# A change to a kernel

A Trainium2 kernel in raw Bass. Each change is traced through the code before it is run; then its result is given, and at the end why.

## The inputs

From the reference program:

~~~python
D_MODEL = 1024
BATCH = 1
SEQ = 2048
DEPTH = 2
N_META = 16
N_MIXERS = 2
N_CONV_LAYERS = (DEPTH + 1) // 2
N_GLA_LAYERS = DEPTH // 2
DN_ALPHA = (2 * DEPTH) ** 0.25
DN_BETA = (8 * DEPTH) ** -0.25
LN_EPS = 1e-5
RMS_EPS = 1e-6
CONV_CH = D_MODEL
CONV_TAPS = 31
CONV_IN = 3 * CONV_CH
GLA_HEADS = 4
GLA_DK = D_MODEL // 2
GLA_DV = D_MODEL
GLA_HK = GLA_DK // GLA_HEADS
GLA_HV = GLA_DV // GLA_HEADS
GLA_GATE_RANK = 16
GLA_TAU = 16.0
GLA_CHUNK = 64
GLA_IN = 2 * GLA_DK + 2 * GLA_DV + GLA_GATE_RANK
DEPTH_2 = 1
D_MIX = D_MODEL
D_ATTN = D_MIX // 2
D_POOL = D_MIX - D_ATTN
HEAD_DIM = 64
N_Q_HEADS = D_ATTN // HEAD_DIM
N_KV_HEADS = 2
Q_PER_KV = N_Q_HEADS // N_KV_HEADS
D_KV = N_KV_HEADS * HEAD_DIM
WINDOW = 128
BLOCK = 128
N_BUCKETS = 32
MAX_DISTANCE = 128
POOL_WINDOWS = (2, 4, 8, 16)
N_POOL_GROUPS = len(POOL_WINDOWS)
POOL_GROUP = D_POOL // N_POOL_GROUPS
D_IN = 2 * D_ATTN + 2 * D_KV + 2 * D_POOL
EPS = 1e-6
NEG = -1e30
_drawn_inputs = setup_inputs
def setup_inputs(seed=0):
    out = dict(first_inputs(seed))
    for name, value in second_inputs(seed + 1).items():
        if name != "x":
            out[name + "_2"] = value
    return out
def setup_inputs(seed=0):
    import zlib
    import numpy as np
    out = dict(_drawn_inputs(seed))
    spreads = {}
    factors = {'conv_b_in': 8.0,
     'conv_b_dw': 8.0,
     'conv_norm_g': 8.0,
     'conv_norm_b': 8.0,
     'conv_b_out': 2.975,
     'gla_b_a': 8.0,
     'gla_norm_g': 8.0,
     'attn_sink_2': 8.0}
    for name, (base, spread) in spreads.items():
        noise = np.random.default_rng([zlib.crc32(name.encode()), seed]).standard_normal(out[name].shape)
        drawn = base * np.exp(spread * noise) if base else spread * noise
        out[name] = __import__('jax').numpy.asarray(drawn.astype(out[name].dtype))
    for name, factor in factors.items():
        out[name] = (out[name] * factor).astype(out[name].dtype)
    return out
~~~

## The kernel

This version passes the check below. Parts that the changes do not touch are left out, as marked.

~~~python
from contextlib import ExitStack
import numpy as np
import concourse.bass as bass
from concourse import mybir
F32 = mybir.dt.float32
F16 = mybir.dt.float16
ACT = mybir.ActivationFunctionType
ALU = mybir.AluOpType
P = 128
D = 1024
KT = D // P
SEQ = 2048
META = 16
L = META + SEQ
# ... lines 15 to 20 left out
WS = 256.0
TW = [416, 416, 416, 408, 408]
TO = [sum(TW[:t]) for t in range(len(TW))]
# ... lines 24 to 26 left out
class Mem:
# ... lines 28 to 34 left out
    def sb(self, name, shape, dt=F32):
        return self.ctx.enter_context(self.nc.sbuf_tensor(f"{self.stage}_{name}", shape, dt))
    def ps(self, name, shape, dt=F32):
        return self.ctx.enter_context(self.nc.psum_tensor(f"{self.stage}_{name}", shape, dt))
# ... lines 39 to 41 left out
class Ahead:
    def __init__(self, nc):
        self.nc, self.sem, self.count = nc, nc.alloc_semaphore(name="loaded_ahead"), 0
        self.half = nc.alloc_semaphore(name="half_loaded_ahead")
# ... lines 46 to 52 left out
def three_pass(nc, out, w_hi, w_lo, x_hi, x_lo, first, last):
    nc.tensor.matmul(out, w_hi, x_hi, start=first, stop=False)
    nc.tensor.matmul(out, w_hi, x_lo, start=False, stop=False)
    return nc.tensor.matmul(out, w_lo, x_hi, start=False, stop=last)
# ... lines 57 to 59 left out
        G, A, Z = 0, 1, 2
# ... lines 61 to 87 left out
        s_prm, s_ps = m.sem("prm_loaded"), m.sem("prm_scaled")
# ... lines 89 to 181 left out
                def gate(j, t):
                    i, w = j * NTT + t, TW[t]
                    act.wait_ge(s_mm[G], i + 1)
                    if i >= 2:
                        act.wait_ge(s_glu, i - 1)
                    nc.scalar.activation(sig[:, i % 2, 0:w], bank(j, t, G), ACT.Tanh, scale=0.5 / WS,
                                         bias=col(j, PRM_BG)).then_inc(s_th, 1)
                    act.wait_ge(s_th, i + 1)
                    nc.scalar.activation(sig[:, i % 2, 0:w], sig[:, i % 2, 0:w], ACT.Copy, scale=0.5, bias=0.5).then_inc(s_sig, 1)
# ... lines 191 to 356 left out
                def gated(j, t):
                    i, w = j * NTT + t, TW[t]
                    dve.wait_ge(s_mm[A], i + 1)
                    dve.wait_ge(s_sig, i + 1)
                    if t == 0 and j >= 2:
                        dve.wait_ge(s_tap, 2 * (j - 1) * DVE_TAPS)
                        dve.wait_ge(s_init, 2 * (j - 1))
                        dve.wait_ge(s_base, 2 * (j - 1))
                        dve.wait_ge(s_ring, slot(2 * j - 3, 8) + 1)
                        dve.wait_ge(s_first, j - 1)
                    nc.vector.scalar_tensor_tensor(
                        out=glu[:, j % 2, HALO + TO[t]:HALO + TO[t] + w], in0=bank(j, t, A), scalar=col(j, PRM_BA),
                        in1=sig[:, i % 2, 0:w], op0=ALU.add, op1=ALU.mult).then_inc(s_glu, 1)
# ... lines 370 to 417 left out
        self.T, self.u = T, u
# ... lines 419 to 433 left out
GROUP = 4 * P
# ... lines 435 to 452 left out
def group_f32(M, k, T, start=None):
# ... lines 454 to 456 left out
def group_split(M, k, T, first=0, n=None, start=None):
# ... lines 458 to 467 left out
def conv_out(nc, ahead, next_loads, rows_in, vecs, rows_out, norm_prm, gate_z, M, H_hi, H_lo):
    g_dram, b_dram, bias_dram = vecs
    with ExitStack() as ctx:
# ... lines 471 to 480 left out
        CG = 4
# ... lines 482 to 495 left out
        part = m.sb("group_sums", [P, 2, GROUP])
# ... lines 497 to 519 left out
        s_sd, s_rs, s_nm, s_u, s_g, s_h = (m.sem("std_done"), m.sem("rstd_done"), m.sem("neg_mean_rstd_done"), m.sem("normalized"),
                                           m.sem("times_g"), m.sem("h_done"))
# ... lines 522 to 539 left out
        def c_half(T, k, lo, first=0, n=None):
# ... lines 541 to 552 left out
        with nc.Block() as block:
# ... lines 554 to 606 left out
                def gate(T, k):
                    n, w = T * KT + k, GROUPS[T][1]
                    pool.wait_ge(c_sl, n + 1)
                    pool.wait_ge(c_sz[n % R], 16 * (n // R) + 16)
                    nc.gpsimd.tensor_tensor(sl[:, n % R, 0:w], sl[:, n % R, 0:w], sz[:, n % R, 0:w], ALU.mult).then_inc(c_m, 1)
# ... lines 612 to 615 left out
                def gated(T, ks):
                    for i, k in enumerate(ks):
                        gate(T, k)
                        if i:
                            low(T, ks[i - 1])
                    if len(ks):
                        low(T, ks[-1])
# ... lines 623 to 674 left out
                def gated(T, ks):
                    for i, k in enumerate(ks):
                        if i == 0:
                            silu(T, k)
                        if i + 1 < len(ks):
                            silu(T, ks[i + 1])
                        high(T, k)
# ... lines 682 to 717 left out
            def _(pe):
                def group_sums(T):
# ... lines 720 to 728 left out
                    for k in range(KT):
                        pe.wait_ge(c_sq, T * KT + k + 1)
                        mm = nc.tensor.matmul(of_group(spread_of(T), k), ones[:, :], c_square(T, k), start=(k < CG), stop=(k >= CG))
# ... lines 732 to 740 left out
                def transposes(s):
                    n = n_of(s)
                    for h in range(2):
# ... lines 744 to 750 left out
                        for q in range(4):
                            c = (4 * h + q) * P
                            mm = nc.tensor.transpose(pt[h][:, q * P:q * P + n], tile(s)[:, c:c + P], ident[0:n, 0:n])
# ... lines 754 to 758 left out
                for s in range(NS + 2):
                    if s < NS:
# ... lines 761 to 764 left out
                        for h in range(2):
                            if s >= 2:
                                pe.wait_ge(s_t, 2 * (s - 2) + h + 1)
                            for k in range(KT):
# ... lines 769 to 772 left out
                                mm = three_pass(nc, po[s % 2][h][0:n, :], c_half(T, k, 0, at, n), c_half(T, k, 1, at, n),
# ... lines 774 to 857 left out
def gla_out(nc, ahead, next_loads, rows_in, vecs, rows_out, pre_g, gain, M, H_hi, H_lo):
    g_dram, b_dram = vecs
    with ExitStack() as ctx:
# ... lines 861 to 874 left out
        s_wh, s_wl, s_gl, s_gs = m.sem("w_hi_done"), m.sem("w_lo_done"), m.sem("gain_loaded"), m.sem("gain_scaled")
# ... lines 876 to 880 left out
        s_u, s_g, s_h = m.sem("normalized"), m.sem("times_g"), m.sem("h_done")
# ... lines 882 to 900 left out
        with nc.Block() as block:
# ... lines 902 to 982 left out
            def _(pe):
                def transposes(s):
                    for h in range(2):
# ... lines 986 to 988 left out
                        for q in range(4):
                            c = (4 * h + q) * P
                            mm = nc.tensor.transpose(pt[s % 2][h][:, q * P:(q + 1) * P], hn[:, s % 2, c:c + P], ident[:, :])
                        mm.then_inc(s_tr, 1)
                for s in range(NR + 2):
                    if s < NR:
                        for h in range(2):
                            if s >= 2:
                                pe.wait_ge(s_t, 2 * (s - 2) + h + 1)
                            for k in range(KT):
# ... lines 999 to 1001 left out
                                mm = three_pass(nc, po[s % 2][h][:, :], x_hi, x_lo, w_hi[:, k, half(h)], w_lo[:, k, half(h)],
# ... lines 1003 to 1064 left out
DV = D // GH
# ... lines 1066 to 1090 left out
def gla_mix(nc, ahead, next_w, w_heads, w_gate, M, H_hi, H_lo):
    with ExitStack() as ctx:
# ... lines 1093 to 1115 left out
        og = m.sb("gated", [P, DV])
# ... lines 1117 to 1135 left out
        s_g, s_bm = m.sem("log_sigmoid"), m.sem("decay_rel")
# ... lines 1137 to 1144 left out
        s_sq, s_l2, s_rst, s_og = m.sem("o_squares"), m.sem("o_log"), m.sem("o_rstd"), m.sem("gated")
        s_ot, s_hi, s_lo = m.sem("oT_psum"), m.sem("mixed_hi"), m.sem("mixed_lo")
# ... lines 1147 to 1183 left out
        def mixed(hd, c, n):
            T, u = (c - 1) // 4, (c - 1) % 4
            c0, w = group_cols(T) if c else (0, META)
            tiles = M.bitcast(F16).rearrange("p (k l) -> p k l", l=2 * L)
            rows = tiles[:, 2 * hd:2 * hd + 2, :]
            first_col = 2 * c0 + (u * P if c else 0)
            return rows[:, :, first_col:first_col + n], rows[:, :, first_col + w:first_col + w + n]
# ... lines 1191 to 1200 left out
        with nc.Block() as block:
# ... lines 1202 to 1267 left out
            def _(act):
# ... lines 1269 to 1294 left out
                def gate(hd, G):
                    g, w = hd * NG + G, (META if G == 0 else GROUP)
                    x, l = xg[:, 0:w], lg[:, 0:w]
                    act.wait_ge(s_lg, g + 1)
                    if (v := past(g)) is not None:
                        act.wait_ge(s_k1, v)
                    if (v := past(Q(hd, max(G - 1, 0)))) is not None:
                        act.wait_ge(s_q1, v)
                    nc.scalar.activation(x, p_lg[:, 0:w], ACT.Identity, bias=wg[:, 4 * P:4 * P + 1]).then_inc(s_x, 1)
                    act.wait_ge(s_x, g + 1)
                    nc.scalar.activation(l, x, ACT.Abs).then_inc(s_ab, 1)
                    act.wait_ge(s_ab, g + 1)
                    nc.scalar.activation(l, l, ACT.Exp, scale=-1.0).then_inc(s_e, 1)
                    act.wait_ge(s_e, g + 1)
                    nc.scalar.activation(l, l, ACT.Ln, bias=one).then_inc(s_ln, 1)
                    act.wait_ge(s_bm, g + 1)
                    if G:
                        nc.scalar.activation(l, x, ACT.Exp, scale=1.0 / TAU).then_inc(s_eq, 1)
                        act.wait_ge(s_eq, Q(hd, G))
                    nc.scalar.activation(x, x, ACT.Exp, scale=-1.0 / TAU).then_inc(s_ek, 1)
                    act.wait_ge(s_sd, SD(hd, G))
                    if (v := past(chunks_done(*before_it(hd, G)))) is not None:
                        act.wait_ge(s_S, v)
                        act.wait_ge(s_kv, KV(*before_it(hd, G)))
                    for lo, hi in ((0, NSM),) if G else ((OR, OR + 1), (OL, OL + 1)):
                        i = nc.scalar.activation(decays(G)[:, lo:hi], smd[:, lo:hi], ACT.Exp, scale=1.0 / TAU)
                    i.then_inc(s_se, 1)
# ... lines 1322 to 1337 left out
                def store_hi(hd, c, n):
                    act.wait_ge(s_ot, ROW(hd, c))
                    hi = mixed(hd, c, n)[0]
                    nc.scalar.activation(hi, oT_bank(hd * NCH + c).rearrange("p (j n) -> p j n", j=2)[:, :, 0:n], ACT.Copy).then_inc(s_hi, 1)
# ... lines 1342 to 1367 left out
            def _(pe):
# ... lines 1369 to 1373 left out
                for G in range(NG):
# ... lines 1375 to 1378 left out
                    for k in range(KT):
                        mm = three_pass(nc, bank[:, 0:n], wa[0][:, k, :], wa[1][:, k, :], H_hi[:, k, tk], H_lo[:, k, tk],
                                        k == 0, k == KT - 1)
                    mm.then_inc(s_a1p, 1)
                def project(hd, G):
                    g, (tk, n) = hd * NG + G, tokens(G)
                    pe.wait_ge(s_wg, 16 * (hd + 1))
                    if G == 0:
                        pe.wait_ge(s_a1, NG)
                    if (v := past(g)) is not None:
                        pe.wait_ge(s_x, v)
                    if G == 0:
                        nc.tensor.matmul(p_lg[:, 0:n], wg[0:32, 0:P], a1m[:, :], start=True, stop=True).then_inc(s_lg, 1)
                    else:
                        nc.tensor.matmul(p_lg[:, 0:n], wg[:, (G - 1) * P:G * P], a1[:, :], start=True,
                                         stop=True).then_inc(s_lg, 1)
                    pe.wait_ge(s_wl, 2 + hd * PIECES + QK_PIECES)
                    both = (p_q, slice(0, DK), s_q1, s_q, past(Q(hd, G - 1))), (p_k, slice(DK, 2 * DK), s_k1, s_k, past(g))
                    for bank, cols, free, done, v in both if G else both[1:]:
                        if v is not None:
                            pe.wait_ge(free, v)
                        for k in range(KT):
                            mm = three_pass(nc, bank[:, 0:n], wqk[0][:, k, cols], wqk[1][:, k, cols], H_hi[:, k, tk],
                                            H_lo[:, k, tk], k == 0, k == KT - 1)
                        mm.then_inc(done, 1)
                def project_vr(hd, G, c, off, n, between=None):
# ... lines 1405 to 1412 left out
                    cols = slice(0, 2 * DV if c else DV)
                    for k in range(KT):
                        if k == KT // 2 and between:
                            between()
                        mm = three_pass(nc, p_vr[cc % 2][0:n, cols], H_hi[:, k, tk], H_lo[:, k, tk], wvr[0][:, k, cols],
                                        wvr[1][:, k, cols], k == 0, k == KT - 1)
                    mm.then_inc(s_vr, 1)
                def scores(hd, G, c, off, n):
# ... lines 1421 to 1426 left out
                    for I in range(n // bl if c else 0):
                        keys = kv[I][:, G % 2, (c - 1) % 4, :] if I else buf(k1, 1, G, w)[:, off:off + bl]
                        mm = nc.tensor.matmul(p_at[0:(I + 1) * bl, I * bl:(I + 1) * bl], keys,
# ... lines 1430 to 1433 left out
                def transpose_o(hd, c, n):
# ... lines 1435 to 1442 left out
                    for j in range(2):
                        mm = nc.tensor.transpose(oT_bank(cc)[:, j * P:j * P + n], og[0:n, j * P:(j + 1) * P], ident[0:n, 0:n])
# ... lines 1445 to 1483 left out
            def _(dve):
# ... lines 1485 to 1490 left out
                def split(hd, qs):
                    for q in qs:
                        hi, lo = piece(q)
# ... lines 1494 to 1498 left out
                def gate(hd, G):
# ... lines 1500 to 1531 left out
                    if G:
                        for I in (1, 2, 3):
                            mi = mids[:, :, I:I + 1].rearrange("p c a -> p (c a)")
                            nc.vector.tensor_tensor(view(OI[I], 4 * (I + 1)).rearrange("p (c j) -> p c j", c=4),
                                                    spread(mi, I + 1), mids[:, :, 0:I + 1], ALU.subtract).then_inc(s_sd, 1)
                    both = ((p_q, buf(q1, 0, G, w), l, (s_q, s_eq), Q(hd, G), DK ** -0.5 / WS, s_q1),
                            (p_k, buf(k1, 1, G, w), x, (s_k, s_ek), g + 1, 1.0 / WS, s_k1))
                    for psum, out, e, ready, count, scale, done in both if G else both[1:]:
# ... lines 1540 to 1545 left out
                        nc.vector.scalar_tensor_tensor(out=out, in0=psum[:, 0:w], scalar=scale, in1=e,
                                                       op0=ALU.mult, op1=ALU.mult).then_inc(done, 1)
                def store_lo(hd, c, n):
                    dve.wait_ge(s_hi, ROW(hd, c))
                    hi, lo = mixed(hd, c, n)
                    nc.vector.tensor_tensor(lo, oT_bank(hd * NCH + c).rearrange("p (j n) -> p j n", j=2)[:, :, 0:n], hi,
                                            ALU.subtract).then_inc(s_lo, 1)
# ... lines 1553 to 1571 left out
                def state(hd, G, c, off, n):
# ... lines 1573 to 1585 left out
                    nc.vector.scalar_tensor_tensor(out=og[0:n, :], in0=p_o[0:n, 0:DV], scalar=ss[0:n, 2:3],
                                                   in1=vr[0:n, cc % VSLOTS, DV:2 * DV], op0=ALU.mult,
                                                   op1=ALU.mult).then_inc(s_og, 1)
                for i, (before, R, V) in enumerate(slots()):
                    for group in before:
                        gate(*group)
                    if R:
                        rows(*R)
                        if i > LEAD:
                            hd, G, c, off, n = CHUNKS[i - LEAD - 1]
                            if c:
                                store_lo(hd, c, n)
# ... lines 1598 to 1602 left out
                store_lo(GH - 1, NCH - 1, P)
# ... lines 1604 to 1609 left out
WCOLS = KT * 2 * P
# ... lines 1611 to 1623 left out
def attn_first_loads(M, w_kv, w_tiles):
    half = [slice(h * (WCOLS // 2), (h + 1) * (WCOLS // 2)) for h in range(2)]
    return [(attn_slot(M, 2 * i + h), w[:, half[h]]) for i, w in enumerate((w_kv, w_tiles[0])) for h in range(2)]
def attn_mix(nc, ahead, next_w, w_tiles, onehot, rel_bias, sink, copies, M, H_hi, H_lo):
    with ExitStack() as ctx:
# ... lines 1629 to 1639 left out
        qT = m.sb("qT", [P, 2, GROUP])
        sg = m.sb("gate", [P, 2, GROUP])
        sb = m.sb("probs", [P, 3, 2, BAND + 1])
        pts = m.sb("probsT", [P, 2, 2, BAND])
        og = m.sb("gated", [P, GROUP])
# ... lines 1645 to 1650 left out
        p_q, p_g = m.ps("p_q", [P, 512]), m.ps("p_gate", [P, 512])
        p_s, p_t = m.ps("p_scores", [P, 2, 512]), m.ps("p_probsT", [P, 2, 512])
        p_ot = [m.ps(f"p_oT{b}", [P, 512]) for b in range(2)]
# ... lines 1654 to 1659 left out
        s_q, s_g, s_qe = m.sem("q_psum"), m.sem("gate_psum"), m.sem("qT_done")
        s_ge, s_gl, s_gs, s_sg = m.sem("gate_exp"), m.sem("gate_log"), m.sem("gate_sigmoid"), m.sem("gate_silu")
        s_og, s_hi, s_lo = m.sem("gated"), m.sem("mixed_hi"), m.sem("mixed_lo")
# ... lines 1663 to 1674 left out
        def mixed(g):
            first = (g // 4) * 2 * L + 2 * (META + g % 4 * GROUP)
            return [M.bitcast(F16)[:, first + o:first + o + GROUP] for o in (0, GROUP)]
        with nc.Block() as block:
            @block.sync
            def _(sp):
# ... lines 1681 to 1683 left out
                def load(p):
                    for h in range(2):
                        sp.wait_ge(s_wl, 2 * p + (h + 1))
                        cols = slice(h * (WCOLS // 2), (h + 1) * (WCOLS // 2))
                        sp.dma_start(wst[:, h, :], w_tiles[p, :, cols]).then_inc(s_w[h], 16)
# ... lines 1689 to 1699 left out
            def _(pool):
# ... lines 1701 to 1710 left out
                def store_lo(g):
                    hi, lo = mixed(g)
                    pool.wait_ge(s_hi, g + 1)
                    nc.gpsimd.tensor_tensor(lo, og[:, :], hi, ALU.subtract).then_inc(s_lo, 1)
                for U in range(NU + 4):
                    if 1 <= U <= NU:
                        divided(U - 1)
                    if U % 4 == 3 and U >= 7:
                        store_lo(U // 4 - 1)
            @block.scalar
            def _(act):
                nc.scalar.preload_act_table_set("natural_log_exp_and_others")
                def split(i, h, buf):
# ... lines 1724 to 1727 left out
                    nc.scalar.activation(set_piece(buf, h), staged(i, h), ACT.Copy, scale=WS).then_inc(s_wh, 1)
# ... lines 1729 to 1731 left out
                nc.scalar.activation(vec[:, :], p_s[0:HEADS, 0, :], ACT.Copy).then_inc(s_bs, 1)
                for h in range(2):
                    split(1, h, w[0])
                for T in range(NBLK // 4):
                    act.wait_ge(s_kp, T + 1)
                    nc.scalar.activation(kT[:, T * GROUP:(T + 1) * GROUP], (p_q, p_g)[T % 2][:, :], ACT.Copy,
                                         scale=1.0 / WS).then_inc(s_kT, 1)
                for T in range(NBLK // 4):
                    act.wait_ge(s_vp, T + 1)
                    nc.scalar.activation(v[:, 4 * T:4 * T + 4, :].rearrange("p t n -> p (t n)"), p_t[:, T % 2, :], ACT.Copy,
                                         scale=1.0 / WS).then_inc(s_v, 1)
                act.wait_ge(s_c, NCONST)
                def q_evac(g):
# ... lines 1745 to 1747 left out
                    nc.scalar.activation(qT[:, g % 2, :], p_q[:, :], ACT.Copy, scale=HD ** -0.5 / WS).then_inc(s_qe, 1)
                def gate(g):
                    par = g % 2
                    act.wait_ge(s_g, g + 1)
                    if g >= 2:
                        act.wait_ge(s_og, g - 1)
                    nc.scalar.activation(sg[:, par, :], p_g[:, :], ACT.Exp, scale=-1.0 / WS).then_inc(s_ge, 1)
                    act.wait_ge(s_ge, g + 1)
                    nc.scalar.activation(sg[:, par, :], sg[:, par, :], ACT.Ln, bias=one[:, :]).then_inc(s_gl, 1)
                    act.wait_ge(s_gl, g + 1)
                    nc.scalar.activation(sg[:, par, :], sg[:, par, :], ACT.Exp, scale=-1.0).then_inc(s_gs, 1)
                q_evac(0)
                def evac_probs(U):
# ... lines 1761 to 1764 left out
                    for h in range(2):
                        nc.scalar.activation(pts[:, U % 2, h, 0:nk * P], p_t[:, h, 0:nk * P], ACT.Copy).then_inc(s_pe, 1)
# ... lines 1767 to 1772 left out
                def store_hi(g):
                    act.wait_ge(s_og, g + 1)
                    nc.scalar.activation(mixed(g)[0], og[:, :], ACT.Copy).then_inc(s_hi, 1)
                for U in range(NU + 4):
# ... lines 1777 to 1779 left out
                    if U < NU:
# ... lines 1781 to 1785 left out
                        if n == 0 and p:
                            act.wait_ge(s_g, g)
# ... lines 1788 to 1790 left out
                        if u == 3:
                            gate(g)
                    if u == 3 and U >= 7:
                        store_hi(g - 1)
            @block.tensor
            def _(pe):
                tk = lambda T, n=GROUP, off=0: slice(META + T * GROUP + off, META + T * GROUP + off + n)
# ... lines 1798 to 1800 left out
                for T in range(NBLK // 4):
                    if T >= 2:
                        pe.wait_ge(s_kT, T - 1)
                    for k in range(KT):
                        mm = three_pass(nc, (p_q, p_g)[T % 2][:, :], wkv[0][:, 0, k, :], wkv[1][:, 0, k, :], H_hi[:, k, tk(T)],
                                        H_lo[:, k, tk(T)], k == 0, k == KT - 1)
                    mm.then_inc(s_kp, 1)
                for T in range(NBLK // 4):
                    if T >= 2:
                        pe.wait_ge(s_v, T - 1)
                    for u in range(4):
                        t = tk(T, P, u * P)
                        for k in range(KT):
                            mm = three_pass(nc, p_t[:, T % 2, u * P:(u + 1) * P], H_hi[:, k, t], H_lo[:, k, t],
                                            wkv[0][:, 1, k, :], wkv[1][:, 1, k, :], k == 0, k == KT - 1)
                    mm.then_inc(s_vp, 1)
                def project(p, g, T, part, ks):
                    bank, done = ((p_q, s_q), (p_g, s_g))[part]
                    if ks[0] == 0:
                        pe.wait_ge(s_wl, 2 * p + (3 + part))
                        if g == 0:
                            pe.wait_ge(s_kT, NBLK // 4)
                        else:
                            pe.wait_ge((s_qe, s_sg)[part], g)
                    for k in ks:
                        mm = three_pass(nc, bank[:, :], w[0][:, part, k, :], w[1][:, part, k, :], H_hi[:, k, tk(T)],
                                        H_lo[:, k, tk(T)], k == 0, k == KT - 1)
                    if ks[-1] == KT - 1:
                        mm.then_inc(done, 1)
                project(0, 0, 0, 0, range(KT))
                pe.wait_ge(s_c, NCONST)
                pe.wait_ge(s_v, NBLK // 4)
                def scores(U):
# ... lines 1834 to 1840 left out
                    for h in range(2):
                        r = slice(h * HD, (h + 1) * HD)
                        mm = nc.tensor.matmul(p_s[:, h, c0:c0 + nk * P], qT[r, g % 2, u * P:(u + 1) * P],
                                              kT[r, first * P:(first + nk) * P], start=True, stop=True)
                    mm.then_inc(s_s, 1)
                def probsT(U):
# ... lines 1847 to 1849 left out
                    for h in range(2):
                        for j in range(band(U % NBLK)[1]):
                            mm = nc.tensor.transpose(p_t[:, h, j * P:(j + 1) * P], sb[:, U % 3, h, j * P:(j + 1) * P], ident[:, :])
                    mm.then_inc(s_pt, 1)
                def outputs(U):
# ... lines 1855 to 1857 left out
                    if u == 0 and g >= 2:
                        pe.wait_ge(s_og, g - 1)
                    for j in range(nk):
                        for h in range(2):
                            r = slice(h * HD, (h + 1) * HD)
                            mm = nc.tensor.matmul(p_ot[g % 2][r, u * P:(u + 1) * P], v[:, first + j, r],
                                                  pts[:, U % 2, h, j * P:(j + 1) * P], start=(j == 0), stop=(j == nk - 1))
                    mm.then_inc(s_pv, 1)
                for U in range(NU + 3):
# ... lines 1867 to 1878 left out
                    if parts[0]:
                        project(*job, parts[0])
                    if 2 <= U < NU + 2:
                        probsT(U - 2)
                    if parts[1]:
                        project(*job, parts[1])
            @block.vector
            def _(dve):
                def split(i, h, hi, lo):
                    dve.wait_ge(s_wh, 2 * i + (h + 1))
                    nc.vector.scalar_tensor_tensor(out=set_piece(lo, h), in0=staged(i, h), scalar=WS, in1=set_piece(hi, h),
                                                   op0=ALU.mult, op1=ALU.subtract).then_inc(s_wl, 1)
# ... lines 1891 to 1901 left out
                def gate(g):
                    dve.wait_ge(s_gs, g + 1)
                    x = sg[:, g % 2, :]
                    nc.vector.scalar_tensor_tensor(out=x, in0=p_g[:, :], scalar=1.0 / WS, in1=x, op0=ALU.mult,
                                                   op1=ALU.mult).then_inc(s_sg, 1)
                def biased(U):
# ... lines 1908 to 1916 left out
                    nc.vector.scalar_tensor_tensor(out=sb[:, U % 3, :, 0:wd], in0=p_s[:, :, c0:c0 + wd], scalar=-1.0,
                                                   in1=bias[:, 2 * p:2 * p + 2, c0:c0 + wd], op0=ALU.mult,
                                                   op1=ALU.subtract).then_inc(s_ad, 1)
# ... lines 1920 to 1930 left out
                def gated(g):
                    dve.wait_ge(s_pv, 4 * g + 4)
                    dve.wait_ge(s_sg, g + 1)
                    if g:
                        dve.wait_ge(s_hi, g)
                        dve.wait_ge(s_lo, g)
                    nc.vector.tensor_tensor(og[:, :], p_ot[g % 2][:, :], sg[:, g % 2, :], ALU.mult).then_inc(s_og, 1)
                for U in range(NU + 4):
# ... lines 1939 to 1943 left out
                    if U < NU:
# ... lines 1945 to 1949 left out
                        if u == 3:
                            gate(g)
                    if u == 3 and U >= 7:
                        gated(g - 1)
def spread_rows(ap, n):
    d = [list(x) for x in ap.ap]
    return bass.AP(ap.tensor, ap.offset, d[:1] + [[0, n]] + d[1:])
WINDOWS = (2, 4, 8, 16)
MARGIN = 8
def edge_counts():
    out = []
    for w in WINDOWS:
        left, right = w // 2, w - 1 - w // 2
        out += [1.0 / (t + right + 1) for t in range(left)]
        out += [1.0 / (left + right + 1 - i) for i in range(1, right + 1)]
    return np.asarray(out, np.float32).reshape(1, -1)
def pool_mix(nc, ahead, next_w, w_pool_in, pool_w, pool_scale, edges, M, H_hi, H_lo):
    G = len(WINDOWS)
    NE = sum(w - 1 for w in WINDOWS)
    NT = SEQ // GROUP
    WIDE = SEQ + 2 * MARGIN
    with ExitStack() as ctx:
        m = Mem(nc, ctx, "pl")
        wst = m.sb("w_stage", [P, 2, WCOLS // 2])
        w = [m.sb("w_hi", [P, 2, KT, 2 * P], F16), m.sb("w_lo", [P, 2, KT, 2 * P], F16)]
# ... lines 1975 to 1981 stand in the diff
        one = m.sb("one", [P, 1])
        p_u = [m.ps(f"p_u{b}", [P, 512]) for b in range(2)]
        p_g = [m.ps(f"p_gate{b}", [P, 512]) for b in range(2)]
        p_y = [m.ps(f"p_y{b}", [P, 512]) for b in range(2)]
        s_w = [m.sem("w_loaded0"), m.sem("w_loaded1")]
        s_wh, s_wl = m.sem("w_hi_done"), m.sem("w_lo_done")
        s_in, s_c, s_ps = m.sem("small_loaded"), m.sem("constants"), m.sem("scale_done")
        s_u, s_ue, s_g = m.sem("u_psum"), m.sem("u_done"), m.sem("gate_psum")
        s_ge, s_gl, s_gs, s_sg = m.sem("gate_exp"), m.sem("gate_log"), m.sem("gate_sigmoid"), m.sem("gate_silu")
        s_y, s_og, s_hi, s_lo = m.sem("y_psum"), m.sem("gated"), m.sem("mixed_hi"), m.sem("mixed_lo")
        s_sum, s_d = m.sem("sums"), m.sem("pooled")
        SUMS = [sum(range(1, g + 1)) + g + 1 for g in range(G)]
        loaded = ahead.count
        def staged(g, h):
            return wst[:, h, :] if g else attn_slot(M, 4 + h)
        def set_piece(buf, g, h):
            return buf[:, g % 2, 4 * h:4 * h + 4, :].rearrange("p k n -> p (k n)")
        def mixed(g, T):
            t16 = M.bitcast(F16)
            first = 2 * ((QT + g) * L + META + T * GROUP)
            return [span(t16, first + o, GROUP) for o in (0, GROUP)]
        with nc.Block() as block:
            @block.sync
            def _(sp):
                sp.dma_start(pw[:, :, :], pool_w.rearrange("g c d -> c g d")).then_inc(s_in, 16)
                sp.dma_start(ps[:, :], pool_scale).then_inc(s_in, 16)
# ... lines 2008 to 2012 left out
                        sp.dma_start(wst[:, h, :], w_pool_in[g, :, h * (WCOLS // 2):(h + 1) * (WCOLS // 2)]).then_inc(s_w[h], 16)
                sp.wait_ge(s_g, NT * G)
                ahead.load(sp, w_out_room(H_hi), w_out_rows(next_w))
            @block.gpsimd
            def _(pool):
                nc.gpsimd.memset(one[:, :], 1.0).then_inc(s_c, 1)
                for side in (0, MARGIN + SEQ):
                    nc.gpsimd.memset(ub[:, :, side:side + MARGIN], 0.0).then_inc(s_c, 1)
            @block.scalar
            def _(act):
                nc.scalar.preload_act_table_set("natural_log_exp_and_others")
                def split(g):
                    for h in range(2):
                        if g == 0:
                            act.wait_ge(ahead.sem, loaded)
                        else:
                            act.wait_ge(s_w[h], 16 * g)
                        if g >= 2:
                            act.wait_ge(s_g, NT * (g - 1))
# ... lines 2032 to 2038 stand in the diff
                    b = g % 2
                    for T in range(NT):
                        i = NT * g + T
                        t = slice(T * GROUP, (T + 1) * GROUP)
                        if T == 1 and g + 1 < G:
                            split(g + 1)
                        act.wait_ge(s_u, i + 1)
                        if g >= 2 and T == 0:
# ... lines 2047 to 2052 stand in the diff
                        act.wait_ge(s_g, i + 1)
                        if g >= 2:
                            act.wait_ge(s_og, NT * (g - 2) + T + 1)
                        nc.scalar.activation(sg[:, b, t], p_g[T % 2][:, :], ACT.Exp, scale=-1.0 / WS).then_inc(s_ge, 1)
                        act.wait_ge(s_ge, i + 1)
# ... lines 2058 to 2088 stand in the diff
                    for h in range(2):
                        dve.wait_ge(s_wh, 2 * g + h + 1)
                        nc.vector.scalar_tensor_tensor(out=set_piece(w[1], g, h), in0=staged(g, h), scalar=WS,
                                                       in1=set_piece(w[0], g, h), op0=ALU.mult, op1=ALU.subtract).then_inc(s_wl, 1)
                split(0)
# ... lines 2094 to 2103 stand in the diff
                    if g:
                        dve.wait_ge(s_y, NT * g)
                    src, lo, hi = ub[:, b, :], 0, WIDE
                    bufs = [(sc, sa), (sa, sc)][b] if (g + 1) % 2 == 0 else [(sa, sc), (sc, sa)][b]
                    for lev in range(g + 1):
                        d0, d1 = (1, 0) if lev == 0 else (2 ** (lev - 1), 2 ** (lev - 1))
                        lo, hi = lo + d0, hi - d1
                        dst = bufs[lev % 2]
                        if done:
                            dve.wait_ge(s_sum, done)
                        nc.vector.tensor_tensor(dst[:, lo:hi], src[:, lo - d0:hi - d0], src[:, lo + d1:hi + d1],
# ... lines 2115 to 2120 stand in the diff
                    e0, e1 = MARGIN + left, MARGIN + SEQ - right
                    dve.wait_ge(s_sum, done)
                    for a, z, c in ((MARGIN, e0, col), (e1, MARGIN + SEQ, col + left)):
                        if z > a:
                            nc.vector.tensor_tensor(out[:, a:z], src[:, a:z], ed[:, c:c + (z - a)], ALU.mult).then_inc(s_sum, 1)
                            done += 1
                            dve.wait_ge(s_sum, done)
                            nc.vector.tensor_tensor(out[:, a:z], out[:, a:z], u[:, a:z], ALU.subtract).then_inc(s_sum, 1)
                            done += 1
                    col += win - 1
# ... lines 2131 to 2154 stand in the diff
        w_hi, w_lo = m.sb("w_hi", [P, KT, D], F16), m.sb("w_lo", [P, KT, D], F16)
        w_in = w_out_room(H_hi)
        loaded = ahead.count
        t = m.sb("rows", [P, 2, D])
        y = m.sb("y", [P, 2, D])
        g_bc = m.sb("g_bc", [P, D])
        ss = m.sb("stats", [P, 2, 4])
        eps = m.sb("eps", [P, 1])
        po = [[m.ps(f"out{b}{h}", [P, 512]) for h in range(2)] for b in range(2)]
        s_wh, s_wl = m.sem("w_hi_done"), m.sem("w_lo_done")
        s_v, s_c = m.sem("vector_loaded"), m.sem("constant")
        s_in = [m.sem("rows_loaded_even"), m.sem("rows_loaded_odd")]
        s_out = [m.sem("rows_stored_even"), m.sem("rows_stored_odd")]
        s_mm, s_sq, s_su, s_rt, s_rs = (m.sem("out_psum"), m.sem("squares"), m.sem("sum"), m.sem("rms"), m.sem("rrms"))
        s_y, s_r = m.sem("normed"), m.sem("rows_done")
        EPSS = RMS_EPS * WS * WS
        def rows(dram, i, first):
            return dram[first + i * P:first + (i + 1) * P, :] if isinstance(i, int) else dram[bass.ds(first + i * P, P), :]
        with nc.Block() as block:
            @block.sync
            def _(sp):
                sp.dma_start(g_bc[:, :], bass.AP(post_g.tensor, post_g.offset, [[0, P], [1, D]])).then_inc(s_v, 16)
                for i in range(2):
                    sp.dma_start(t[:, i, :], rows(rows_in, i, META)).then_inc(s_in[i], 16)
                def tile(i, b, j=0, last=False):
                    sp.wait_ge(s_r, i + 1)
                    sp.dma_start(rows(rows_out, i, 0), t[:, b, :]).then_inc(s_out[b], 16)
                    if not last:
                        sp.wait_ge(s_out[b], 16 * j + 16)
                        sp.dma_start(t[:, b, :], rows(rows_in, i + 2, META)).then_inc(s_in[b], 16)
# ... lines 2185 to 2202 left out
            def _(act):
                act.wait_ge(ahead.sem, loaded)
                for k in range(KT):
                    nc.scalar.activation(w_hi[:, k, :], w_in[:, k, :], ACT.Copy, scale=WS).then_inc(s_wh, 1)
# ... lines 2207 to 2218 left out
            def _(pe):
                def at(T, u):
                    i = 4 * T + u
                    if (v := past(2 * i - 2)) is not None:
                        pe.wait_ge(s_y, v)
                    for h in range(2):
                        for k in range(KT):
                            hi, lo = group_split(M, k, T, P * u, P)
                            cols = slice(h * 512, h * 512 + 512)
                            if isinstance(i, int) and i == 0 and h == 0:
                                pe.wait_ge(s_wl, k + 1)
                            mm = three_pass(nc, po[u % 2][h][:, :], hi, lo, w_hi[:, k, cols], w_lo[:, k, cols], k == 0,
                                            k == KT - 1)
                    mm.then_inc(s_mm, 1)
                for u in range(4):
                    at(0, u)
                with pe.Fori(1, SEQ // GROUP) as T:
# ... lines 2236 to 2238 left out
            def _(dve):
                for k in range(KT):
                    dve.wait_ge(s_wh, k + 1)
                    nc.vector.scalar_tensor_tensor(out=w_lo[:, k, :], in0=w_in[:, k, :], scalar=WS, in1=w_hi[:, k, :],
                                                   op0=ALU.mult, op1=ALU.subtract).then_inc(s_wl, 1)
                dve.wait_ge(s_v, 16)
                def tile(i, b, j):
# ... lines 2246 to 2252 left out
                    for h in range(2):
                        c = slice(h * 512, h * 512 + 512)
                        nc.vector.scalar_tensor_tensor(out=y[:, b, c], in0=po[b][h][:, :], scalar=ss[:, b, 3:4], in1=g_bc[:, c],
                                                       op0=ALU.mult, op1=ALU.mult).then_inc(s_y, 1)
                    dve.wait_ge(s_in[b], 16 * j + 16)
                    dve.wait_ge(s_y, 2 * i + 2)
                    nc.vector.tensor_tensor(t[:, b, :], t[:, b, :], y[:, b, :], ALU.add).then_inc(s_r, 1)
                body(dve, tile)
def program(nc, xT, x_rows, conv_w, conv_prm, norm_prm, conv_w_out, conv_b_out, ln_g, ln_b, gla_w, gla_w_a, gla_w_gate,
# ... lines 2262 to 2267 left out
    with ExitStack() as ctx:
        H_hi = ctx.enter_context(nc.sbuf_tensor("H_hi", [P, KT, L], F16))
        H_lo = ctx.enter_context(nc.sbuf_tensor("H_lo", [P, KT, L], F16))
        M = ctx.enter_context(nc.sbuf_tensor("mixed", [P, KT * L], F32))
        ahead = Ahead(nc)
        conv_mix(nc, ahead, conv_w_out, xT, conv_w, conv_prm, gate_z, H_hi, H_lo, M)
        conv_out(nc, ahead, gla_first_loads(M, gla_w, gla_w_a), x_rows, (ln_g[0:1], ln_b[0:1], conv_b_out), h1, norm_prm,
                 gate_z, M, H_hi, H_lo)
        gla_mix(nc, ahead, gla_w_out, gla_w, gla_w_gate, M, H_hi, H_lo)
        gla_out(nc, ahead, attn_first_loads(M, w_kv, w_attn), h1, (ln_g[1:2], ln_b[1:2]), h2, pre_g, gla_gain, M, H_hi, H_lo)
        attn_mix(nc, ahead, w_pool[0], w_attn, onehot, rel_bias, sink, copies, M, H_hi, H_lo)
        pool_mix(nc, ahead, w_out, w_pool, pool_w, pool_scale, edges, M, H_hi, H_lo)
        final_layer(nc, ahead, post_g, h2, out, M, H_hi)
# ... lines 2281 to 2290 left out
def layout(i):
# ... lines 2292 to 2297 left out
    part = lambda w, j, n: w[:, j * n:(j + 1) * n]
    gla_w = np.stack([np.concatenate([k_major(np.concatenate([part(q, j, DK), part(k, j, DK)], 1)),
                                      k_major(np.concatenate([part(v, j, DV), part(r, j, DV)], 1))], 1) for j in range(GH)])
# ... lines 2301 to 2303 left out
    for c in range(4):
        w_a[:, :, 32 * c:32 * c + rank] = k_major(a).reshape(P, KT, rank)
        for j in range(GH):
            w_gate[j, 32 * c:32 * c + rank, c * P:(c + 1) * P] = part(i["gla_w_a2"][0], j, DK)
# ... lines 2308 to 2313 left out
    return dict(
# ... lines 2315 to 2320 left out
        w_attn=np.stack([np.concatenate([k_major(part(wq[:, channels], p, P)), k_major(part(wg[:, channels], p, P))], 1)
# ... lines 2322 to 2325 left out
        w_pool=np.stack([k_major(np.concatenate([part(wu, g, P), part(wp, g, P)], 1)) for g in range(QT)]),
# ... lines 2327 to 2338 left out
~~~

## The check

Each version is built for the chip and then run in the instruction-level simulator with its race detector on. The run must end, and the outputs must be finite and agree with the reference within bounds. A version can fail by a data race, a semaphore race, a deadlock, NaN or inf, wrong values, a read of memory that it has not written, or a refusal by the build. The simulator fills memory that was never written with NaN and refuses most reads of bytes that still belong to an earlier tile. The race detector takes semaphore waits and drains, with what follows from them, as order. Queue order serves between TensorE's matmuls and transposes, except in the row-tile case below; on another engine it does not order a compute instruction's write after an earlier compute instruction's read, whatever the distance. It also counts as data races, when nothing orders them, two engines on one PSUM bank and 32-partition quadrant, reads included; two matmuls from different row tiles of one tiling mode into one bank and quadrant; and two Pool instructions in which different Q7 cores both read or both write the same 16 partitions, the cores being counted from each operand's start partition. A wait on an engine's compute instruction covers its earlier compute instructions. Most reads of SBUF or PSUM bytes last written under another tensor's name are refused, padding included.

## Change 1, to the kernel above

~~~diff
--- before.py
+++ after.py
@@ -1975,7 +1975,7 @@
         ub = m.sb("u", [P, 2, WIDE])
         sa, sc = m.sb("sums_a", [P, WIDE]), m.sb("sums_b", [P, WIDE])
         sg = m.sb("gate", [P, 2, SEQ])
-        og = m.sb("gated", [P, GROUP])
+        og = m.sb("gated", [P, 2, GROUP])
         pw = m.sb("pool_w", [P, G, P])
         ps = m.sb("pool_scale", [P, G])
         ed = m.sb("edges", [P, NE])
@@ -2032,7 +2032,7 @@
                         nc.scalar.activation(set_piece(w[0], g, h), staged(g, h), ACT.Copy, scale=WS).then_inc(s_wh, 1)
                 def store_hi(g, T):
                     act.wait_ge(s_og, NT * g + T + 1)
-                    nc.scalar.activation(mixed(g, T)[0], og[:, :], ACT.Copy).then_inc(s_hi, 1)
+                    nc.scalar.activation(mixed(g, T)[0], og[:, T % 2, :], ACT.Copy).then_inc(s_hi, 1)
                 split(0)
                 act.wait_ge(s_c, 3)
                 for g in range(G):
@@ -2047,6 +2047,8 @@
                             act.wait_ge(s_d, g - 1)
                         nc.scalar.activation(ub[:, b, MARGIN + T * GROUP:MARGIN + (T + 1) * GROUP], p_u[T % 2][:, :], ACT.Copy,
                                              scale=1.0 / WS).then_inc(s_ue, 1)
+                        if g:
+                            store_hi(g - 1, T)
                     for T in range(NT):
                         i = NT * g + T
                         t = slice(T * GROUP, (T + 1) * GROUP)
@@ -2058,31 +2060,39 @@
                         nc.scalar.activation(sg[:, b, t], sg[:, b, t], ACT.Ln, bias=one[:, :]).then_inc(s_gl, 1)
                         act.wait_ge(s_gl, i + 1)
                         nc.scalar.activation(sg[:, b, t], sg[:, b, t], ACT.Exp, scale=-1.0).then_inc(s_gs, 1)
-                    for T in range(NT):
-                        store_hi(g, T)
+                for T in range(NT):
+                    store_hi(G - 1, T)
             @block.tensor
             def _(pe):
                 pe.wait_ge(s_in, 48)
+                def project(g, T, part):
+                    banks, done, read = ((p_u, s_u, s_ue), (p_g, s_g, s_sg))[part]
+                    i, t = NT * g + T, slice(META + T * GROUP, META + (T + 1) * GROUP)
+                    if i >= 2:
+                        pe.wait_ge(read, i - 1)
+                    for k in range(KT):
+                        cols = slice(part * P, (part + 1) * P)
+                        mm = three_pass(nc, banks[T % 2][:, :], w[0][:, g % 2, k, cols], w[1][:, g % 2, k, cols],
+                                        H_hi[:, k, t], H_lo[:, k, t], k == 0, k == KT - 1)
+                    mm.then_inc(done, 1)
+                def pooled(g, T):
+                    i = NT * g + T
+                    pe.wait_ge(s_d, g + 1)
+                    if i >= 2:
+                        pe.wait_ge(s_og, i - 1)
+                    y = (sa, sc)[g % 2]
+                    nc.tensor.matmul(p_y[T % 2][:, :], pw[:, g, :], y[:, MARGIN + T * GROUP:MARGIN + (T + 1) * GROUP],
+                                     start=True, stop=True).then_inc(s_y, 1)
                 for g in range(G):
                     pe.wait_ge(s_wl, 2 * g + 2)
-                    for part, banks, done, read in ((0, p_u, s_u, s_ue), (1, p_g, s_g, s_sg)):
-                        for T in range(NT):
-                            i, t = NT * g + T, slice(META + T * GROUP, META + (T + 1) * GROUP)
-                            if i >= 2:
-                                pe.wait_ge(read, i - 1)
-                            for k in range(KT):
-                                cols = slice(part * P, (part + 1) * P)
-                                mm = three_pass(nc, banks[T % 2][:, :], w[0][:, g % 2, k, cols], w[1][:, g % 2, k, cols],
-                                                H_hi[:, k, t], H_lo[:, k, t], k == 0, k == KT - 1)
-                            mm.then_inc(done, 1)
                     for T in range(NT):
-                        i = NT * g + T
-                        pe.wait_ge(s_d, g + 1)
-                        if i >= 2:
-                            pe.wait_ge(s_og, i - 1)
-                        y = (sa, sc)[g % 2]
-                        nc.tensor.matmul(p_y[T % 2][:, :], pw[:, g, :], y[:, MARGIN + T * GROUP:MARGIN + (T + 1) * GROUP],
-                                         start=True, stop=True).then_inc(s_y, 1)
+                        project(g, T, 0)
+                        if g:
+                            pooled(g - 1, T)
+                    for T in range(NT):
+                        project(g, T, 1)
+                for T in range(NT):
+                    pooled(G - 1, T)
             @block.vector
             def _(dve):
                 def split(g):
@@ -2094,10 +2104,37 @@
                 dve.wait_ge(s_in, 48)
                 nc.vector.tensor_scalar(ps[:, :], ps[:, :], 1.0, None, ALU.mult).then_inc(s_ps, 1)
                 dve.wait_ge(s_c, 3)
+                def gate(g, T):
+                    i, t = NT * g + T, slice(T * GROUP, (T + 1) * GROUP)
+                    dve.wait_ge(s_gs, i + 1)
+                    nc.vector.scalar_tensor_tensor(out=sg[:, g % 2, t], in0=p_g[T % 2][:, :], scalar=1.0 / WS, in1=sg[:, g % 2, t],
+                                                   op0=ALU.mult, op1=ALU.mult).then_inc(s_sg, 1)
+                def gated(g, T):
+                    i, t = NT * g + T, slice(T * GROUP, (T + 1) * GROUP)
+                    dve.wait_ge(s_y, i + 1)
+                    dve.wait_ge(s_sg, i + 1)
+                    dve.wait_ge(s_ps, 1)
+                    if i >= 2:
+                        dve.wait_ge(s_hi, i - 1)
+                        dve.wait_ge(s_lo, i - 1)
+                    nc.vector.scalar_tensor_tensor(out=og[:, T % 2, :], in0=p_y[T % 2][:, :], scalar=ps[:, g:g + 1],
+                                                   in1=sg[:, g % 2, t], op0=ALU.mult, op1=ALU.mult).then_inc(s_og, 1)
+                def store_lo(g, T):
+                    hi, lo = mixed(g, T)
+                    dve.wait_ge(s_hi, NT * g + T + 1)
+                    nc.vector.tensor_tensor(lo, og[:, T % 2, :], hi, ALU.subtract).then_inc(s_lo, 1)
+                def mix(g):
+                    for T in range(NT):
+                        gated(g, T)
+                        if T:
+                            store_lo(g, T - 1)
+                    store_lo(g, NT - 1)
                 col = 0
                 done = 0
                 for g, win in enumerate(WINDOWS):
                     b, left, right = g % 2, win // 2, win - 1 - win // 2
+                    if g:
+                        mix(g - 1)
                     if g + 1 < G:
                         split(g + 1)
                     dve.wait_ge(s_ue, NT * (g + 1))
@@ -2115,6 +2152,8 @@
                                                 ALU.add).then_inc(s_sum, 1)
                         done += 1
                         src = dst
+                        if lev == min(g, 2):
+                            gate(g, 0)
                     y = (sa, sc)[b]
                     u = ub[:, b, :]
                     out = y
@@ -2131,24 +2170,9 @@
                     dve.wait_ge(s_sum, done)
                     nc.vector.scalar_tensor_tensor(out=out[:, e0:e1], in0=src[:, e0:e1], scalar=1.0 / win, in1=u[:, e0:e1],
                                                    op0=ALU.mult, op1=ALU.subtract).then_inc(s_d, 1)
-                    for T in range(NT):
-                        i, t = NT * g + T, slice(T * GROUP, (T + 1) * GROUP)
-                        dve.wait_ge(s_gs, i + 1)
-                        nc.vector.scalar_tensor_tensor(out=sg[:, b, t], in0=p_g[T % 2][:, :], scalar=1.0 / WS, in1=sg[:, b, t],
-                                                       op0=ALU.mult, op1=ALU.mult).then_inc(s_sg, 1)
-                    for T in range(NT):
-                        i, t = NT * g + T, slice(T * GROUP, (T + 1) * GROUP)
-                        dve.wait_ge(s_y, i + 1)
-                        dve.wait_ge(s_sg, i + 1)
-                        dve.wait_ge(s_ps, 1)
-                        if i:
-                            dve.wait_ge(s_hi, i)
-                            dve.wait_ge(s_lo, i)
-                        nc.vector.scalar_tensor_tensor(out=og[:, :], in0=p_y[T % 2][:, :], scalar=ps[:, g:g + 1],
-                                                       in1=sg[:, b, t], op0=ALU.mult, op1=ALU.mult).then_inc(s_og, 1)
-                        hi_, lo_ = mixed(g, T)
-                        dve.wait_ge(s_hi, i + 1)
-                        nc.vector.tensor_tensor(lo_, og[:, :], hi_, ALU.subtract).then_inc(s_lo, 1)
+                    for T in range(1, NT):
+                        gate(g, T)
+                mix(G - 1)
 def final_layer(nc, ahead, post_g, rows_in, rows_out, M, H_hi):
     with ExitStack() as ctx:
         m = Mem(nc, ctx, "fo")
~~~

### Trace

1. The diff, hunk by hunk.
   - `og` grows from [P, GROUP] to [P, 2, GROUP].
   - ACT `store_hi` reads `og[:, T % 2, :]`.
   - ACT: `store_hi(g - 1, T)` now follows each `ub` evacuation. The trailing one runs for G - 1.
   - PE: `project` and `pooled` become functions. `pooled(g - 1, T)` (`p_y`, `s_d`, `s_og`, `s_y`) interleaves with u projections (`p_u`), and gate projections (`p_g`) come last.
   - DVE: `gate`, `gated`, `store_lo` and `mix` are added. `mix(g - 1)` opens stage g.
   - DVE: `gate(g, 0)` sits inside the sum levels, `gate(g, 1..3)` follows `s_d`, and `mix(G - 1)` ends the stream.

2. Space. NT = 4, G = 4, GROUP = 512, L = 2064. `H_hi` and `H_lo` take 33024 B each and M takes 66048, in all 132096. Pool stage: `wst` 8192, two `w` 16384, `ub` 16512, `sa`+`sc` 16512, `sg` 16384, `og` 4096, `pw` 2048, `ps` 16, `ed` 26*4 = 104, `one` 4. That is 80252. The total is 212348 B. The Trainium skill's SBUF page gives 224 KiB less a 16 KiB descriptor scratch, i.e. about 208 KiB. The margin is about 480 B. Rounding the three small tensors up to 32 B costs 68 more and leaves about 410. Six PSUM tensors of one bank each are unchanged. It fits on these figures; any unseen fixed allocation would have to exceed about 410 B.

3. `og` slots. With NT = 4, T % 2 equals i % 2 across groups. `gated` at i = 2 rewrites slot 0 after `s_hi` >= 1 and `s_lo` >= 1, the two readers of i = 0. At i = 4 (g = 1, T = 0) it waits for 3 and 3, covering i = 2. At i = 15 it waits for 14, covering i = 13. `store_lo` reads DVE's own `og` after `s_hi` >= i+1, and ACT raised that only after `s_og` >= i+1. Both the write-after-read and the read-after-write are closed by semaphores.

4. `p_y` banks. `pooled` at i >= 2 waits `s_og` >= i - 1, so the reader of i - 2 is finished. `gated` waits `s_y` >= i+1. No third engine touches the bank.

5. `p_u` and `p_g`. `project` waits `s_ue` or `s_sg` >= i - 1, as the removed loop did. ACT reads `p_g` in its first Exp, then Ln and Exp follow with waits on `s_ge` and `s_gl`. DVE reads the same bank only after `s_gs` >= i+1, so the two readers never overlap. The bank is refilled after `s_sg`, which covers both.

6. Could `sg` be overwritten now that `gated` is late? In g = 2, T = 0, ACT waits `s_og` >= NT*0+0+1 = 1, so the read in `gated(0, 0)` is over. For g = 3, T = 3 it waits 8, `gated(1, 3)`. DVE's own `gate` then `gated` pair goes through `s_sg` >= i+1. The counts are exact.

7. Sum buffers. `y` for g = 0 is `sa`, still being read by `pooled(0, T)` when stage 1 starts. Stage 1 levels write (`sa`, `sc`), but `dve.wait_ge(s_y, NT * g)` = 4 precedes them. Stage 2 waits 8, stage 3 waits 12. The last `y` is `sc` and nothing overwrites it before `pooled(3, T)`. Each level after the first of stage 0 still carries its own `s_sum` wait with `gate(g, 0)` inserted after level `min(g, 2)`, and `done` is not altered by `gate`. The later edge operations wait `s_sum` again.

8. `ub`. ACT in g = 2, T = 0 waits `s_d` >= 1, the last reader of `ub` slot 0 in stage 0. In g = 3 it waits 2. `mix` does not read `ub`.

9. Weights. ACT `split(2)` waits `s_g` >= 4, every gate matmul of g = 0. Gate projections still come after u projections, so `s_g` also covers both uses of `w`. DVE's low half waits `s_wh`, which follows that. `pooled` reads only `pw`. The load conditions at lines 2008 to 2012 are left out; the increments they could use (`s_wh`, `s_wl`, `s_g`) keep their counts and meaning.

10. Early reload of `H_hi`: sync waits `s_g` >= 16. The sixteenth is `project(3, 3, 1)`, still the last reader of H in PE order, and the final `pooled` calls use `sc` and `pw`. The TensorE page says matmuls complete in program order, so this closes.

11. Is there a cycle at start? Stage 0: PE u projections, ACT evacuations with `split(1)` at T = 1, DVE `split(1)`, then `s_ue` >= 4. DVE level 0 then `gate(0, 0)` needs `s_gs` >= 1. That needs `s_g` >= 1, whose projection i = 0 waits for nothing further. PE i = 2 for part 1 waits `s_sg` >= 1, just given. i = 3 needs 2, which comes from `gate(0, 1)` after `s_d` = 1. `s_d` needs no later PE work.

12. Stage 1. PE: `s_wl` >= 4, `project(1,0,0)` (`s_ue` >= 3), `pooled(0,0)` (`s_d` >= 1), giving `s_y` = 1. DVE `gated(0,0)` gives `s_og` = 1. ACT evacuates (1,0), `s_ue` = 5, then `store_hi(0,0)` gives `s_hi` = 1. PE `project(1,1,0)` needs `s_ue` 4, `pooled(0,1)` follows, `gated(0,1)`, then `store_lo(0,0)` on `s_hi` 1. PE `project(1,2,0)` needs `s_ue` 5, `pooled(0,2)` needs `s_og` 1. ACT T = 1: `split(2)` with `s_g` >= 4 already met and `s_w` fed by a `wst` free since DVE `split(1)` in stage 0. Then evacuation and `store_hi(0,1)` on `s_og` 2. T = 3 needs `s_ue` 6, `s_og` 2 for PE; `gated(0,3)` needs `s_hi` 2, `s_lo` 2. All move.

13. DVE then does `split(2)` (`s_wh` 5, 6 already given), `s_ue` 8, `s_y` 4, levels 0 and 1, and `gate(1,0)` on `s_gs` 5. PE gate i = 4 needs `s_sg` 3, i = 5 needs 4, both given in stage 0. i = 6 needs 5, from `gate(1,0)`. No loop.

14. Middle and end. Stage 2: ACT `split(3)` needs `s_g` 8, all raised before PE enters g = 2. `gate(2,0)` falls after level 2, `gate(3,0)` after level 2 of 4. Each needs only i = 8 or 12, gated on `s_sg` 7 or 11 of the prior stage. At the end PE runs `pooled(3,T)`, ACT `store_hi(3,T)` and DVE `mix(3)`: `store_lo(3,3)` needs `s_hi` 16, fed by `s_og` 16. Counts finish at 16.

15. Values and M. `mixed` writes for g = 0 might overlap the `attn_slot` staging read by `split(0)`. Both splits finish before `s_og` 1, since PE needed `s_wl` 2 and DVE `split(0)` waited on `s_wh` 2. Arithmetic and indices of each function match the removed code; `ps` is covered by `s_ps`. Every semaphore keeps one incrementing engine.

16. Weighing. The riskiest access is the late read of `sa`/`sc` by `pooled(g - 1, T)` against the next stage's sums, closed by `dve.wait_ge(s_y, NT * g)`. The space margin of about 410 B is the residual doubt. The forecast is a pass.

Verdict before the run: it passes the check (chance of passing: 90 in 100).

### Result

The version passed the check. It also gave the right result on a Trainium2 chip.

## Why change 1 passed

A near version deadlocked:

~~~text
DeadlockException: Deadlock detected!
simulate(): machine quiescent with 43 timeline(s) still parked — deadlock:
  core 0 I-22586: parked on SemWait { wait: SyncWait { sync_type: semaphore, id: 105, ant_name: Some("pl_w_lo_done"), wait_mode: sem_ge_imm, wait_value: Some(5), wait_reg: None }, receive_overhead_ns: 0 }
  core 0 I-22643: parked on SemWait { wait: SyncWait { sync_type: semaphore, id: 117, ant_name: Some("pl_gated"), wait_mode: sem_ge_imm, wait_value: Some(1), wait_reg: None }, receive_overhead_ns: 8 }
[cut]
~~~

From that version to this one:

~~~diff
--- before.py
+++ after.py
@@ -2134,8 +2134,8 @@
                 for g, win in enumerate(WINDOWS):
                     b, left, right = g % 2, win // 2, win - 1 - win // 2
+                    if g:
+                        mix(g - 1)
                     if g + 1 < G:
                         split(g + 1)
-                    if g:
-                        mix(g - 1)
                     dve.wait_ge(s_ue, NT * (g + 1))
                     if g:
~~~

The riskiest place is the DVE order at the top of stage g: `mix(g - 1)` must precede `split(g + 1)`. At g = 1, ACT evacuates (1, 0) and then runs `store_hi(0, 0)`, which waits for `s_og` >= 1. Only the following trip, T = 1, reaches ACT's `split(2)`, which raises `s_wh` to 5. In this version DVE runs `gated(0, 0)` first, so `s_og` reaches 1, ACT moves on, and DVE's `split(2)` finds `s_wh` at 5.

The near version put `split(g + 1)` first. DVE then waits for `s_wh` >= 5 before any `gated`, while ACT waits for `s_og` >= 1 before its split. That is a cycle. The message's `pl_gated` wait for 1 fits ACT's `store_hi(0, 0)`, or PE's `pooled(0, 2)`, which also waits for 1. Its `pl_w_lo_done` wait for 5 is likely the sync engine's later weight load, whose wait is left out. That is a consequence, since `s_wl` reaches 5 only after DVE's `split(2)`. The DVE wait itself is not in the printed part of the message.

The rule comes from the code: each engine runs its stream in order, so a wait must not stand before the instruction that indirectly satisfies it.

The trace in hindsight. The forecast was right. Steps 12 and 13 decided it. They carried `gated(0,0)` to `s_og` = 1, ACT through `store_hi(0,0)` to `split(2)`, and only then DVE to its own split with `s_wh` 5 and 6 given. Step 12's claim that `wst` is free for the next load, and step 9's remark on the load conditions, rested on left-out lines. The passing run settles the space doubt of step 2: 212348 B against about 208 KiB built. The trace did not ask what the opposite order of `mix` and `split` would do, which is where the near version stopped.

To carry over. When work from one stage is deferred into the next on several engines, check its place against every other wait in each engine's stream: here the deferred `mix` had to precede the `split` whose input ACT produces only after consuming `mix`'s first result.
